# A change to a kernel

A Trainium2 kernel in raw Bass. Each change is traced through the code before it is run; then its result is given, and at the end why.

## The inputs

From the reference program:

~~~python
D_MODEL = 1024
BATCH = 1
SEQ = 256
DEPTH = 2
DEC_BATCH = 8
DEC_SEQ = 1
PAST_LEN = 1024
PAGE_SIZE = 128
N_POOL_LAYERS = (DEPTH + 1) // 2
N_NSA_LAYERS = DEPTH // 2
POOL_WINDOWS = (2, 4, 8, 16)
N_POOL_GROUPS = len(POOL_WINDOWS)
POOL_GROUP = D_MODEL // N_POOL_GROUPS
POOL_BUF = max(POOL_WINDOWS) - 1
N_HEADS = 16
HEAD_DIM = D_MODEL // N_HEADS
N_KV_HEADS = 4
GQA = N_HEADS // N_KV_HEADS
CMP_BLOCK = 32
SLC_BLOCK = 64
SLC_TOPK = 16
WINDOW = 512
Q_BLOCK = 64
N_BRANCH = 3
KV_W = N_KV_HEADS * HEAD_DIM
Q_W = N_HEADS * HEAD_DIM
NSA_IN_COLS = Q_W + 6 * KV_W + N_BRANCH * N_HEADS
FORCE_BONUS = 1000.0
D_FF = 3584
N_EXPERTS = 8
TOP_K = 2
EPS = 1e-6
NEG = -1e30
kernel_name = 'pool_nsa_hybrid_decode_step'
_drawn_inputs = setup_inputs
def setup_inputs(seed: int = 0) -> dict:
    key = jax.random.key(seed)
    k = jax.random.split(key, 24)
    f32 = jnp.float32
    n_pages = PAST_LEN // PAGE_SIZE
    n_used = DEC_BATCH * n_pages
    n_phys = n_used + n_used // 4
    win_buf = min(WINDOW, PAST_LEN)
    def nrm(kk, shape, s):
        return jax.random.normal(kk, shape, f32) * s
    page_table = jax.random.permutation(k[5], n_phys)[:n_used].astype(jnp.int32).reshape(DEC_BATCH, n_pages)
    return {
        'x_prompt': nrm(k[0], (BATCH, SEQ, D_MODEL), 1.0),
        'x_sample': nrm(k[1], (DEC_BATCH, DEC_SEQ, D_MODEL), 1.0),
        'state_pool': nrm(k[2], (N_POOL_LAYERS, DEC_BATCH, POOL_BUF, D_MODEL), 1.0),
        'cache_kv': nrm(k[3], (N_NSA_LAYERS, n_phys, PAGE_SIZE, 4, N_KV_HEADS, HEAD_DIM), 1.0),
        'state_win': nrm(k[4], (N_NSA_LAYERS, DEC_BATCH, win_buf, 2, N_KV_HEADS, HEAD_DIM), 1.0),
        'page_table': page_table,
        'norm_mix': 1.0 + nrm(k[6], (DEPTH, D_MODEL), 0.05),
        'w_pool': nrm(k[7], (N_POOL_LAYERS, N_POOL_GROUPS, POOL_GROUP, POOL_GROUP), POOL_GROUP ** -0.5),
        'pool_scale': 0.5 + nrm(k[8], (N_POOL_LAYERS, D_MODEL), 0.05),
        'w_nsa_in': nrm(k[9], (N_NSA_LAYERS, D_MODEL, NSA_IN_COLS), D_MODEL ** -0.5),
        'w_cmp_k': (1.0 + nrm(k[10], (N_NSA_LAYERS, CMP_BLOCK, N_KV_HEADS), 0.1)) / CMP_BLOCK,
        'w_cmp_v': (1.0 + nrm(k[11], (N_NSA_LAYERS, CMP_BLOCK, N_KV_HEADS), 0.1)) / CMP_BLOCK,
        'w_nsa_out': nrm(k[12], (N_NSA_LAYERS, Q_W, D_MODEL), Q_W ** -0.5),
        'norm_ffn': 1.0 + nrm(k[13], (DEPTH, D_MODEL), 0.05),
        'w_ffn_gate': nrm(k[14], (N_POOL_LAYERS, D_MODEL, D_FF), D_MODEL ** -0.5),
        'w_ffn_up': nrm(k[15], (N_POOL_LAYERS, D_MODEL, D_FF), D_MODEL ** -0.5),
        'w_ffn_down': nrm(k[16], (N_POOL_LAYERS, D_FF, D_MODEL), D_FF ** -0.5),
        'w_router': nrm(k[17], (N_NSA_LAYERS, D_MODEL, N_EXPERTS), D_MODEL ** -0.5),
        'w_moe_gate': nrm(k[18], (N_NSA_LAYERS, N_EXPERTS, D_MODEL, D_FF), D_MODEL ** -0.5),
        'w_moe_up': nrm(k[19], (N_NSA_LAYERS, N_EXPERTS, D_MODEL, D_FF), D_MODEL ** -0.5),
        'w_moe_down': nrm(k[20], (N_NSA_LAYERS, N_EXPERTS, D_FF, D_MODEL), D_FF ** -0.5),
        'norm_final': 1.0 + nrm(k[21], (D_MODEL,), 0.05),
    }
def setup_inputs(seed=0):
    import zlib
    import numpy as np
    out = dict(_drawn_inputs(seed))
    spreads = {}
    factors = {'w_cmp_k': 8.0, 'w_cmp_v': 6.163}
    for name, (base, spread) in spreads.items():
        noise = np.random.default_rng([zlib.crc32(name.encode()), seed]).standard_normal(out[name].shape)
        drawn = base * np.exp(spread * noise) if base else spread * noise
        out[name] = __import__('jax').numpy.asarray(drawn.astype(out[name].dtype))
    for name, factor in factors.items():
        out[name] = (out[name] * factor).astype(out[name].dtype)
    return out
~~~

## The kernel

This version passes the check below. Parts that the changes do not touch are left out, as marked.

~~~python
from contextlib import ExitStack
import numpy as np
import concourse.bass as bass
from concourse import mybir
F32 = mybir.dt.float32
I32 = mybir.dt.int32
U32 = mybir.dt.uint32
ALU = mybir.AluOpType
ACT = mybir.ActivationFunctionType
AX = mybir.AxisListType.X
P = 128
D = 1024
NC = D // P
TP = 256
TS = 8
# ... lines 16 to 20 left out
NH, NKV, GQA, HD = 16, 4, 4, 64
# ... lines 22 to 25 left out
NPAGE = PAST // PAGE
# ... lines 27 to 35 left out
NE = 8
FG = 512
NG = DFF // FG
FS = FG // P
NSLOT = 7
TILE = NC * FG
TT = T // 3
CT = 32
NT = 3
BAND0 = P + POOL_BUF + 1
BAND = BAND0 + P + 2 * TS
CAP = NT * CT
ITEM_TILES = (3, 2, 3, 3, 2, 3, 3, 2)
LT = ITEM_TILES[-1]
# ... lines 50 to 55 left out
LOOP0 = NE - 1
# ... lines 57 to 59 left out
PART_AT = (0, 2048)
PART_W = (512, 384)
PART_R = (4, 3)
HW = sum(PART_W)
SLOPES = np.exp2(-8.0 * np.arange(1, NH + 1, dtype=np.float32) / NH).astype(np.float32)
def constants():
# ... lines 66 to 68 left out
    out["ident"] = np.eye(P)
# ... lines 70 to 111 left out
    before = np.zeros((P, TS))
    before[TS:] = np.repeat(np.eye(TS), POOL_BUF, axis=0) * np.tile(np.arange(POOL_BUF) >= POOL_BUF + 1 - w, TS)[:, None] / w
    return np.concatenate([full[:P, :BAND0], full[P:, P:], own, before], axis=1)
def const_columns():
    at, cols = 0, {}
    for name, a in constants().items():
        cols[name] = (at, a.shape[1])
        at += a.shape[1]
    return cols, at
class Steps:
    def __init__(self, eng, sem):
        self.eng, self.sem, self.n, self.per, self.it = eng, sem, 0, 0, None
    def __call__(self, ins):
        ins.then_inc(self.sem, 1)
        self.n += 1
    def settle(self):
        if self.it is None:
            self.eng.wait_ge(self.sem, self.n)
        else:
            self.eng.wait_ge(self.sem, self.it * self.per + self.n)
# ... lines 132 to 140 left out
def build(nc, x_prompt, x_sample, state_pool, cache_kv, state_win, page_table, norm_mix, w_pool, pool_scale,
# ... lines 142 to 146 left out
    with ctx:
        def sb(name, shape, dt=F32):
            return ctx.enter_context(nc.sbuf_tensor(name, shape, dt))
        def sem(name):
            return ctx.enter_context(nc.semaphore(name))
        mm = nc.tensor.matmul
        tr = nc.tensor.transpose
        Q_SLOT0 = (DENSE_TILES + 3) % NSLOT
        cols, n_const = const_columns()
        n_const -= 4 * BAND
        cst = sb("cst", [P, n_const])
        def K(name, rows=P):
            a, n = cols[name]
            return cst[0:rows, a:a + n]
        ident = K("ident")
# ... lines 162 to 179 left out
        banks = ctx.enter_context(nc.psum_tensor("banks", [P, 8, 512], F32))
        def carve(base, *sizes):
            out, at = [], 0
            for n in sizes:
                out.append(base[:, at:at + n])
                at += n
            assert at <= base.shape[1], (at, base.shape)
# ... lines 187 to 237 left out
        PT = [arena[:, at:at + 512] for at in (0, 512, 6 * T, 10 * T)]
# ... lines 239 to 252 left out
        msg = msg_f.rearrange("p (t n) -> p t n", t=NT)
        mh = mh_f.rearrange("p (t n) -> p t n", t=NT)
# ... lines 255 to 272 left out
        consts_in, vecs_in, xin, xsin, states_in, wpool_in, band_in, small_in, wcmp_in = (
            sem(n) for n in ("consts_in", "vecs_in", "xin", "xsin", "states_in", "wpool_in", "band_in", "small_in",
                             "wcmp_in"))
        tile_in = [sem(f"tile_in{s}") for s in range(NK)]
        kv_in = [sem(f"kv_in{k}") for k in range(12)]
        stage_in = [sem(f"stage_in{i}") for i in range(3)]
        stored, rows_moved = sem("stored"), sem("rows_moved")
        g_in, rows_ready = sem("g_in"), sem("rows_ready")
        xt_ps, xt_act, xt_dve, tok_sums, tok_root, vec_ps, vec_sb, wkT_ps, wkT_sb, wb_ready = (
            sem(n) for n in ("xt_ps", "xt_act", "xt_dve", "tok_sums", "tok_root", "vec_ps", "vec_sb", "wkT_ps", "wkT_sb",
                             "wb_ready"))
        sq_ready, sq_added, ms_ready, rms_ready, h_ready = (sem(n) for n in (
            "sq_ready", "sq_added", "ms_ready", "rms_ready", "h_ready"))
        band_ready, pool_ps, pool_act, pool_dve, mixed, pool_added = (sem(n) for n in ("band_ready", "pool_ps", "pool_act", "pool_dve", "mixed", "pool_added"))
        gu_ps, silu_done, hid_done, down_ps, ffn_added = (sem(n) for n in (
            "gu_ps", "silu_done", "hid_done", "down_ps", "ffn_added"))
        proj_ps, gate_scaled, proj_dve, nat_ps, nat_act, nat_dve, gates_ps, gate_e, gates_ready = (sem(n) for n in (
            "proj_ps", "gate_scaled", "proj_dve", "nat_ps", "nat_act", "nat_dve", "gates_ps", "gate_e", "gates_ready"))
        qz_zero, qz_ready, cp_ready, vcp_ps, vcp_sb, rep_ps, vcz_ready, cs_ps, cs_in, cs_exp, cs_w = (
            sem(n) for n in ("qz_zero", "qz_ready", "cp_ready", "vcp_ps", "vcp_sb", "rep_ps", "vcz_ready", "cs_ps",
                             "cs_in", "cs_exp", "cs_w"))
        kt_ps, kt_act, kt_dve, sc_done, comp_ps, comp_read, picked_all, xc_ps, kc_act, kc_dve, kc_used = (sem(n) for n in (
            "kt_ps", "kt_act", "kt_dve", "sc_done", "comp_ps", "comp_read", "picked_all", "xc_ps", "kc_act", "kc_dve", "kc_used"))
        dec_max, dec_exp, imp_in, imp_ps, gd_ps, dec_sum, dec_scaled, cr_sb, vd_ps = (sem(n) for n in (
            "dec_max", "dec_exp", "imp_in", "imp_ps", "gd_ps", "dec_sum", "dec_scaled", "cr_sb", "vd_ps"))
        ps_ps, ps_in, ps_max, ps_exp, pw_ready, pt_ps, pt_sb, pv_done, o_sb = (sem(n) for n in (
            "ps_ps", "ps_in", "ps_max", "ps_exp", "pw_ready", "pt_ps", "pt_sb", "pv_done", "o_sb"))
# ... lines 300 to 307 stand in the diff
        od_nat, odt_ps = sem("od_nat"), sem("odt_ps")
        xw_ready, rt_ps, xn_norm = sem("xw_ready"), sem("rt_ps"), sem("xn_norm")
        rows_sb, xg_in, xe_half = sem("rows_sb"), sem("xg_in"), sem("xe_half")
        ident_in = sem("ident_in")
        dve_steps, filled, wq_ready = sem("dve_steps"), sem("filled"), sem("wq_ready")
        KV_TILE0 = DENSE_TILES
        Q_TILE0 = KV_TILE0 + 3
        O_TILE0 = Q_TILE0 + 2
        assert O_TILE0 + 2 == USES_BEFORE * NSLOT
        N_PROJ = 21
        ROUNDS = 12
        def slot_view(s, shape):
            if shape == "up":
                return ring[:, s, :].rearrange("p (c f) -> p c f", c=NC)
            return ring[:, s, :].rearrange("p (q n) -> p q n", q=FS)
        def extra(s):
# ... lines 324 to 335 left out
        ring_f = ring[:, :, :].rearrange("p s n -> p (s n)")
        def expert_view(kind, k):
            if kind != DOWN:
                return ring_f[:, 4 * HW * k:4 * HW * (k + 1)]
            part, q = divmod(k, 4)
            n = PART_R[part] * D
            at = part * 4 * PART_R[0] * D + q * n
            return ring_f[:, at:at + n]
        def used(i, kind, k):
            return i * EXPERT_TILES + (kind * NK + k + 1)
        def tiles_before(i):
            if isinstance(i, int):
                return sum(ITEM_TILES[:i])
            return i * LT + (sum(ITEM_TILES[:LOOP0]) - LOOP0 * LT)
        def part_tiles_before(i):
# ... lines 351 to 363 stand in the diff
            return 16 * (TS if VALUE_CHUNK[k] < NPAGE else 1) + (part_value(k // 2) if k % 2 == 0 else 0)
        GCOL = QW + 6 * KVW
        w_in_v = w_nsa_in[0].rearrange("(c p) n -> p c n", p=P)
        block = ctx.enter_context(nc.Block())
        @block.sync
        def _(sp):
            sp.dma_start(cst[:, 0:2 * P], consts[:, 0:2 * P]).then_inc(ident_in, 16)
            sp.dma_start(x_nat, x_prompt[0].rearrange("(j p) d -> p j d", p=P)).then_inc(xin, 16)
            sp.dma_start(samp[0:TS, :], x_sample.rearrange("b q d -> (b q) d")).then_inc(xsin, 16)
            sp.dma_start(band_f, consts[:, n_const:]).then_inc(band_in, 16)
            for n, v in enumerate((norm_mix[0], norm_mix[1], norm_ffn[0], norm_ffn[1], norm_final, pool_scale[0])):
                sp.dma_start(vec_rows[8 * n:8 * n + 8, :], v.rearrange("(c p) -> c p", p=P)).then_inc(vecs_in, 16)
            sp.dma_start(samp[TS:P, :], state_pool[0].rearrange("b j d -> (b j) d")).then_inc(states_in, 16)
            for g in range(4):
                sp.dma_start(wpool[:, g], w_pool[0, g].rearrange("(c p) e -> p c e", p=P)).then_inc(wpool_in, 16)
            sp.dma_start(g_row[0:TS, :], bc(norm_mix[0], 0, TS)).then_inc(g_in, 16)
            sp.dma_start(g_row[96:P, :], bc(norm_mix[0], 0, 32)).then_inc(g_in, 16)
            def load_pages(b, half, dst, c0, c1, done):
                for n in range(4):
                    at = b * NPAGE + half * 4 + n
                    pid = sp.value_load(pages[0:1, at:at + 1], min_val=0, max_val=cache_kv.shape[1] - 1)
# ... lines 385 to 395 left out
            def value_chunk(k):
                c = VALUE_CHUNK[k]
                dst = vchunk[k].rearrange("p (b n) -> p b n", b=TS)
                if c < NPAGE:
                    for b in range(TS):
                        at = b * NPAGE + c
                        pid = sp.value_load(pages[0:1, at:at + 1], min_val=0, max_val=cache_kv.shape[1] - 1)
                        src = cache_kv[0, bass.ds(pid, 1)].rearrange("o t s k d -> (o t) (s k d)")
                        sp.dma_start(dst[:, b], src[:, 3 * KVW:4 * KVW]).then_inc(kv_in[k], 16)
                else:
                    rows = slice(P * (c - NPAGE), P * (c - NPAGE + 1))
                    sp.dma_start(dst, state_win[0, :, rows, 1].rearrange("b p k d -> p b (k d)")).then_inc(kv_in[k], 16)
# ... lines 408 to 469 left out
            def expert_tile(i, kind, k, weights):
                if kind == UP:
                    sp.wait_ge(tile_used, used(i, GATE, k))
                elif kind == DOWN:
                    sp.wait_ge(tile_used, used(i, UP, min(k + 1, NK - 1)))
                elif not isinstance(i, int) or i > 0:
                    sp.wait_ge(tile_used, (i - 1) * EXPERT_TILES + (DOWN * NK + k + 1))
# ... lines 477 to 495 left out
            def chosen(i):
                return sp.value_load(items[0:1, i:i + 1] if isinstance(i, int) else items[0:1, bass.ds(i, 1)],
                                     min_val=0, max_val=NR * NE - 1)
            sp.wait_ge(table_ready, 1)
            for i in range(1, LOOP0):
# ... lines 501 to 503 left out
            with sp.Fori(LOOP0, count) as i:
# ... lines 505 to 515 left out
        def _(gp):
# ... lines 517 to 542 left out
            for j in range(2):
                rows = slice(j * P, (j + 1) * P)
                gp.dma_start(new_kv_prompt[0, 0, rows].rearrange("t s k d -> t (s k d)"), kvn[:, j, 0:4 * KVW]
                             ).then_inc(stored, 16)
                gp.dma_start(new_win_prompt[0, 0, rows].rearrange("t s k d -> t (s k d)"), kvn[:, j, 4 * KVW:]
# ... lines 548 to 561 left out
            def fetch_rows(i, nt):
                gp.wait_ge(rows_sb, i + 1)
                gp.wait_ge(xe_ps, i + 1)
                gp.indirect_dma_start(out=xg[0:CT * nt, :], out_offset=None, in_=h_rows,
                                      in_offset=bass.IndirectOffsetOnAxis(ap=rows_of[0:CT * nt, 0:1], axis=0)
                                      ).then_inc(xg_in, 16)
            gp.wait_ge(stored, 16 * 10)
            for i in range(LOOP0):
                fetch_rows(i, ITEM_TILES[i + 1])
            gp.wait_ge(xg_in, 16 * LOOP0)
            gp.dma_start(g_final[0:TT, :], bc(norm_final, 0, TT)).then_inc(xg_in, 16)
        @block.tensor
        def _(pe):
# ... lines 575 to 588 left out
            for c in range(NC):
                for j in range(2):
                    tr(banks[:, c, j * P:(j + 1) * P], x_nat[:, j, c * P:(c + 1) * P], ident)
                tr(banks[:, c, TP:T], samp[0:TS, c * P:(c + 1) * P], ident[0:TS, 0:TS]).then_inc(xt_ps, 1)
            pe.wait_ge(vecs_in, 6 * 16)
            pe.wait_ge(xt_dve, 1)
            tr(banks[:, 0, 0:48], vec_rows[:, :], ident[0:48, 0:48]).then_inc(vec_ps, 1)
            pe.wait_ge(band_ready, 1)
            for c in (1, 2, 3, 4, 5, 6, 7, 0):
# ... lines 598 to 603 left out
                mm(banks[:, c, 0:BAND0], x_nat[:, 0, c * P:(c + 1) * P], band[:, c // 2, 0:BAND0],
                   start=True, stop=False, skip_group_check=True)
            pe.wait_ge(band_ready, 3)
            pe.wait_ge(states_in, 16)
            def pool_chunk(c):
                mm(banks[:, c, P:TP], x_nat[:, 1, c * P:(c + 1) * P], band[:, c // 2, BAND0:BAND0 + P],
                   start=False, stop=False, skip_group_check=True)
                mm(banks[:, c, TP:T + TS], samp[:, c * P:(c + 1) * P], band[:, c // 2, BAND0 + P:],
                   start=False, stop=True, skip_group_check=True).then_inc(pool_ps, 1)
# ... lines 613 to 688 left out
            for n in range(N_PROJ):
# ... lines 690 to 696 left out
                if n == N_PROJ - 1:
                    pe.wait_ge(small_in, 3 * 16)
                    w, rows = w_gates[:, :, :], 48
                else:
# ... lines 701 to 703 left out
                    w, rows = slot_view(t % NSLOT, "up"), P
                for c in range(NC):
# ... lines 706 to 711 left out
                    else:
                        at = c * FG + (n - 12) % GQA * P
                        lhs = wq[(n - 12) // GQA][:, at:at + P]
                    last = mm(banks[0:rows, n % 4, 0:T], lhs, hT[:, c], start=(c == 0), stop=(c == NC - 1))
                last.then_inc(proj_ps, 1)
            pe.wait_ge(cp_ready, 3)
            for a in range(2):
                last = tr(banks[0:NCMP_P, 7, P * a:P * (a + 1)], vcp[:, a, :], ident)
            last.then_inc(vcp_ps, 1)
            pe.wait_ge(proj_dve, 12)
            for w in range(9):
                j, quad = divmod(w, 3)
                rows = P if j < 2 else TS
# ... lines 725 to 728 left out
                for c in range(4):
                    last = tr(banks[0:rows, 4 + w % 4, c * P:(c + 1) * P], zkv[:, 4 * quad + c, j * P:j * P + rows],
                              ident)
# ... lines 732 to 734 left out
            for j in range(3):
                rows = P if j < 2 else TS
                last = tr(banks[0:rows, 5, 48 * j:48 * (j + 1)], gz[0:48, j * P:j * P + rows], ident[0:48, 0:48])
# ... lines 738 to 740 left out
            for b in range(TS):
                last = tr(banks[:, b // 4, P * (b % 4):P * (b % 4 + 1)],
                          cmp_rows[:, 2 * b:2 * b + 2].rearrange("p m d -> p (m d)"), ident)
# ... lines 744 to 746 left out
            for r, kind in enumerate((KS_, KW_)):
                for a in range(2):
                    mm(banks[:, 3, TS * r:TS * (r + 1)], qa[:, a], zkv[:, 2 * kind + a, TP:T],
                       start=(r == 0 and a == 0), stop=(a == 1), skip_group_check=True)
            pe.wait_ge(nat_act, 5)
            pe.wait_ge(gate_e, 1)
            def prompt_compressed():
                pe.wait_ge(kc_dve, 8)
                for a in range(2):
                    for g in range(GQA):
                        last = mm(banks[32 * g:32 * (g + 1), 1, 256 * a:256 * (a + 1)], kcz_cols[:, a], qT[:, a, g, 0:TP],
                                  start=True, stop=True, skip_group_check=True)
                last.then_inc(cs_ps, 1)
            def prompt_compressed_rows():
                pe.wait_ge(cr_sb, 1)
                for n in range(4):
                    last = tr(banks[:, 1, P * n:P * (n + 1)], pc_turned[:, P * n:P * (n + 1)], ident)
                last.then_inc(cs_ps, 1)
            def compressed_scores():
                pe.wait_ge(kc_act, 4)
                pe.wait_ge(kc_dve, 4)
                for j in range(2):
                    for a in range(2):
                        for i in range(4):
                            b, rows = 2 * i + j, slice(32 * i, 32 * (i + 1))
                            last = mm(banks[rows, 3, 32:32 + NCMP_D], qz[:, a, b, rows], kcT[b // 4][:, b % 4, a],
                                      start=False, stop=(j == 1 and a == 1), skip_group_check=True)
                last.then_inc(kc_used, 1)
            def key_round(r):
# ... lines 776 to 778 left out
                for i in range(4):
                    if r:
                        pe.wait_ge(kt_dve if i % 2 else kt_act, 2 * (r - 1) + i // 2 + 1)
                    for c in range(4):
                        last = tr(banks[:, 4 + i, P * c:P * (c + 1)], kpart[p][:, i, c, P * a:P * (a + 1)], ident)
                    last.then_inc(kt_ps, 1)
            def score_round(r):
# ... lines 786 to 795 left out
                for i in range(4):
                    rows = slice(32 * i, 32 * (i + 1))
                    last = mm(banks[rows, piece, :], qz[:, a, 2 * i + j, rows], KT[:, r % 2, i], start=(j == 0 and a == 0),
                              stop=(j == 1 and a == 1), skip_group_check=True)
# ... lines 800 to 820 left out
            for i in range(2):
                last = tr(banks[:, 7, P * i:P * (i + 1)], pcp_f[:, P * i:P * (i + 1)], ident)
# ... lines 823 to 838 left out
            def prompt_transposes(pair):
                m, a, g, i = where(pair)
                for k2 in range(2):
# ... lines 842 to 845 left out
                    for r in range(2):
                        for t in range(i + 1):
                            at = (r * (i + 1) + t) * P
                            last = tr(banks[:, 2 + k2, at:at + P], PR[:, n % 8, r, t * P:(t + 1) * P], ident)
                    last.then_inc(pt_ps, 1)
            def prompt_values(pair):
                m, a, g, i = where(pair)
                if i == 0:
                    if m >= 2:
                        pe.wait_ge(o_sb, m - 1)
                    mm(banks[:, m % 2, 0:TP], vcz[:, m], pcT, start=True, stop=False, skip_group_check=True)
                pe.wait_ge(pt_sb, 2 * pair + 2)
                for r, kind in enumerate((VS_, VW_)):
                    for t in range(i + 1):
                        for k2 in range(2):
                            half = slice(HD * k2, HD * (k2 + 1))
                            at = (r * (i + 1) + t) * P
                            c0 = kind * KVW + (2 * a + k2) * HD
                            last = mm(banks[half, m % 2, i * P:(i + 1) * P], kvn[:, t, c0:c0 + HD],
                                      PT[(2 * pair + k2) % 4][:, at:at + P], start=False, stop=(r == 1 and t == i),
                                      skip_group_check=True)
                            if r == 1 and t == i:
                                last.then_inc(pv_done, 1)
            def compressed_value_rows():
                for b in range(TS):
                    x, z = divmod(b, 2)
                    for a in range(2):
                        last = mm(banks[32 * x:32 * (x + 1), 6, KVW * z + P * a:KVW * z + P * (a + 1)],
                                  vcT[b // 4][:, b % 4, a], ident, start=True, stop=True, skip_group_check=True)
                last.then_inc(pdt_ps, 1)
            def compressed_weight_columns():
                pe.wait_ge(imp_in, 1)
                for x in range(4):
                    last = mm(banks[32 * x:32 * (x + 1), 3, 0:32], sc_c, ident[:, 32 * x:32 * (x + 1)],
                              start=True, stop=True, skip_group_check=True)
                last.then_inc(pdt_ps, 1)
            def selected_weight_columns():
                pe.wait_ge(dec_scaled, 1)
                for c in range(8):
                    last = tr(banks[:, c // 4, (c % 4) * P:(c % 4 + 1) * P], sc_s[:, c * P:(c + 1) * P], ident)
                    if c % 4 == 3:
                        last.then_inc(pdt_ps, 1)
            def window_weight_columns():
                pe.wait_ge(dec_scaled, 2)
                for c in range(4):
                    last = tr(banks[:, 7, c * P:(c + 1) * P], sc_w[:, c * P:(c + 1) * P], ident)
                last.then_inc(pdt_ps, 1)
            def own_weight_columns():
                pe.wait_ge(pdt_sb, 6)
                for r in range(2):
                    last = tr(banks[0:TS, 7, P * r:P * (r + 1)], pn[:, r, :], ident)
                last.then_inc(pdt_ps, 1)
            def decode_values(k):
                outs = [banks[32 * x:32 * (x + 1), 6, :] for x in range(4)]
                cols = [slice(32 * x, 32 * (x + 1)) for x in range(4)]
                if k == 0:
                    pe.wait_ge(pdt_sb, 5)
                    for x in range(4):
                        mm(outs[x], PcT[cols[x], :], vcn[cols[x]], start=True, stop=False, skip_group_check=True)
                if k == VALUE_CHUNK.index(NPAGE):
                    pe.wait_ge(pdt_sb, 6)
                if k < 12:
# ... lines 908 to 910 left out
                    for x in range(4):
                        last = mm(outs[x], prob[:, cols[x]], vchunk[k][:, 512 * x:512 * (x + 1)], start=False, stop=False,
                                  skip_group_check=True)
                    last.then_inc(vd_ps, 1)
                else:
                    pe.wait_ge(pdt_sb, 7)
                    for r, kind in enumerate((VS_, VW_)):
                        for z in range(2):
                            for x in range(4):
                                last = mm(banks[cols[x], 6, KVW * z:KVW * (z + 1)], PnT[0:TS, r, cols[x]],
                                          kvs[0:TS, kind * KVW:(kind + 1) * KVW], start=False, stop=(r == 1),
                                          skip_group_check=True)
                    last.then_inc(vd_ps, 1)
            def decode_outputs():
                pe.wait_ge(od_nat, 1)
                for n in range(4):
                    last = tr(banks[:, 7, P * n:P * (n + 1)], odn[:, P * n:P * (n + 1)], ident)
# ... lines 928 to 952 left out
            def after_out(c):
# ... lines 954 to 956 left out
                for j in range(NTC):
                    last = mm(banks[0:TT, 7, NE * j:NE * (j + 1)], xw[:, c, j * TT:(j + 1) * TT], router[:, c, :],
                              start=(c == 0 and j == 0), stop=(c == NC - 1), skip_group_check=True)
# ... lines 960 to 968 left out
                for j in range(NTC):
                    last = tr(banks[0:TT, 1 + j, (c % 4) * P:(c % 4 + 1) * P], xw[:, c, j * TT:(j + 1) * TT], ident)
# ... lines 971 to 985 left out
            for j in range(NTC):
                last = tr(banks[0:TT, 0, j * P:(j + 1) * P], rms[:, j * TT:(j + 1) * TT], ident)
# ... lines 988 to 997 left out
            def gather(nt):
                cap = CT * nt
# ... lines 1000 to 1005 left out
                last.then_inc(xe_ps, 1)
            def rows_of_next(i):
                pe.wait_ge(P_ready, i + 2)
                for j in range(NTC):
                    for t in range(LT):
                        for hf in range(2):
                            q = 2 * hf + t
                            last = mm(banks[CT * q:CT * (q + 1), 4, :], Pm[0:TT, j, CT * t:CT * (t + 1)],
                                      xn[0:TT, j, 512 * hf:512 * (hf + 1)], start=(j == 0), stop=(j == NTC - 1),
                                      skip_group_check=True)
                last.then_inc(xe_ps, 1)
            def turn_next(i):
                pe.wait_ge(rows_sb, i * 1 + 1)
                for b in range(4):
                    last = tr(banks[:, 5, P * b:P * (b + 1)], xg[:, P * b:P * (b + 1)], ident)
                last.then_inc(xe_ps, 1)
            def turn_rows(i, nt):
                cap = CT * nt
                pe.wait_ge(xg_in, i * 16 + 16)
                for c in range(NC):
                    last = tr(banks[:, 4 + c // 4, (c % 4) * cap:(c % 4 + 1) * cap],
                              xg[0:cap, c * P:(c + 1) * P], ident[0:cap, 0:cap])
                last.then_inc(xe_ps, 1)
            keep_clock(2, 4)
            pe.wait_ge(xn_act, 5)
            pe.wait_ge(xn_dve, 1)
            pe.wait_ge(P_ready, 1)
            gather(ITEM_TILES[0])
            mm(banks[:, 5, 0:P], ones, ident, start=True, stop=True).then_inc(so_ps, NC)
# ... lines 1035 to 1055 stand in the diff
                    if c == 0 and not first:
                        pe.wait_ge(xe_sb, i * 2 + 2)
                    wait_expert_tile(pe, i, GATE, c)
                    for t in range(nt):
                        last = products(GATE, c, t, expert_view(GATE, c))
                        if c == NC - 1 and t < nt - 1:
                            last.then_inc(mgu_ps, 1)
                    last.then_inc(tile_used, 1)
                    if not first:
                        scatter(i - 1, before, c)
            def up_stage(i, first, nt, after):
                for c in range(NC):
                    wait_expert_tile(pe, i, UP, c)
                    for t in range(nt):
                        if c == 0:
                            pe.wait_ge(msilu, tiles_before(i) + (t + 1))
# ... lines 1072 to 1079 stand in the diff
                            pe.wait_ge(so_added, i * NC + NC)
                        pe.wait_ge(G_ready, i + 1)
                        if isinstance(i, int):
                            pe.wait_ge(P_ready, i + 2)
                            for j in range(NTC):
                                last = mm(banks[0:CT * after, 6, 400:401], Pm[0:TT, j, 0:CT * after],
                                          K("token", TT)[:, j:j + 1], start=(j == 0), stop=(j == NTC - 1))
                        for j in range(NTC):
                            last = mm(banks[0:CT * nt, 7, j * TT:(j + 1) * TT], Gm[0:TT, j, 0:CT * nt], ident[0:TT, 0:TT],
                                      start=True, stop=True)
                        last.then_inc(gt_ps, 1)
                    if c == 3 and not isinstance(i, int):
                        rows_of_next(i)
            def down_products(k, nt, places):
                part, q4 = divmod(k, 4)
                w = expert_view(DOWN, k).rearrange("p (r n) -> p r n", n=D)
                for r in range(PART_R[part]):
# ... lines 1097 to 1123 stand in the diff
                        turn_rows(i, after)
                    if k == 3 and not isinstance(i, int):
                        turn_next(i)
                    if not isinstance(i, int) and k < 6:
                        if k == 5:
                            pe.wait_ge(xe_sb, i * 2 + 4)
                        rows_of_x(k)
            def scatter(i, nt, c):
                if c == 0:
                    pe.wait_ge(gt_sb, i + 1 if isinstance(i, int) else i * 2 + (2 - LOOP0))
                    pe.wait_ge(yn_sb, i + 1 if isinstance(i, int) else i * 2 + (2 - LOOP0))
                if c >= 2:
                    pe.wait_ge(so_added, i * NC + (NC + c - 1))
                for q in range(4):
                    at = c * P + CT * q
                    last = mm(banks[CT * q:CT * (q + 1), 6 + c % 2, 0:T], ynat[0:CT * nt, at:at + CT], GT[0:CT * nt, :],
                              start=True, stop=True, skip_group_check=True)
                last.then_inc(so_ps, 1)
            def rows_of_x(w):
                j, hf = divmod(w, 2)
                for c in range(4):
                    mm(banks[0:TT, w, c * P:(c + 1) * P], xT[:, 4 * hf + c, j * TT:(j + 1) * TT], ident,
                       start=(c == 0), stop=(c == 3), skip_group_check=True)
            def item(i, first, nt, before, after):
                gate_stage(i, first, nt, before)
                up_stage(i, first, nt, after)
                down_stage(i, nt, after)
            for i in range(LOOP0):
                item(i, i == 0, ITEM_TILES[i], ITEM_TILES[i - 1], ITEM_TILES[i + 1])
            pe.wait_ge(table_ready, 1)
            count = pe.value_load(n_items[0:1, 0:1], min_val=NE, max_val=MAXI)
            with pe.Fori(LOOP0, count) as i:
                item(i, False, LT, NT, LT)
                keep_clock(1, 7)
                pe.wait_ge(gt_sb, i * 2 + (2 - LOOP0))
                pe.wait_ge(yn_sb, i * 2 + (1 - LOOP0))
            for j in range(NTC):
                mm(banks[0:TT, 2 * j, :], GT[0:64, j * TT:(j + 1) * TT], ynat[0:64, 0:512],
                   start=False, stop=True, skip_group_check=True).then_inc(yt_ps, 1)
                mm(banks[0:TT, 2 * j + 1, :], GT2[64:P, j * TT:(j + 1) * TT], ynat[64:P, 512:1024],
                   start=False, stop=True, skip_group_check=True).then_inc(yt_ps, 1)
        @block.scalar
        def _(act):
# ... lines 1167 to 1187 left out
            for c in range(5, NC):
                act.wait_ge(xt_ps, c + 1)
                nc.scalar.copy(xT[:, c], banks[:, c, 0:T]).then_inc(xt_act, 1)
# ... lines 1191 to 1205 left out
            for w in range(0, 9, 2):
# ... lines 1207 to 1209 left out
                nc.scalar.copy(dst, banks[0:(P if j < 2 else TS), 4 + w % 4, :]).then_inc(nat_act, 1)
# ... lines 1211 to 1214 left out
            for dst, x in ((kcT[0], 0), (vcT[0], 1)):
                for hf in range(2):
                    v = banks[HD * hf:HD * (hf + 1), 0, :].rearrange("p (b n s a k) -> p b a n s k", b=4, n=16, s=2, a=2)
                    for k2 in range(2):
                        nc.scalar.copy(dst[HD * k2:HD * (k2 + 1), :, :, 16 * hf:16 * (hf + 1)], v[:, :, :, :, x, k2]
                                       ).then_inc(kc_act, 1)
            for r in range(ROUNDS):
                for i in (0, 2):
# ... lines 1223 to 1225 left out
                    nc.scalar.copy(KT[:, r % 2, i], banks[:, 4 + i, :]).then_inc(kt_act, 1)
                if r == 0:
                    act.wait_ge(cs_ps, 1)
                    nc.scalar.copy(pc_turned, banks[:, 1, :]).then_inc(cr_sb, 1)
# ... lines 1230 to 1239 left out
            nc.scalar.copy(pcT, banks[:, 7, 0:TP]).then_inc(pdt_sb, 1)
            act.wait_ge(pdt_ps, 2)
            nc.scalar.copy(vcn, banks[:, 6, :].rearrange("p (z n) -> p z n", z=2)).then_inc(pdt_sb, 1)
            act.wait_ge(pdt_ps, 3)
            nc.scalar.copy(PcT, banks[:, 3, 0:32]).then_inc(pdt_sb, 1)
            for q in range(2):
                act.wait_ge(pdt_ps, q + 4)
                nc.scalar.copy(hT[:, 2 + 2 * q:4 + 2 * q, 0:2 * P], banks[:, q, :].rearrange("p (m n) -> p m n", m=2)
# ... lines 1248 to 1250 left out
            for p in range(18):
# ... lines 1252 to 1259 left out
                if p >= 2:
                    width = 2 * P * (p % 2 + 1)
                    for q in (2 * p - 4, 2 * p - 3):
# ... lines 1263 to 1265 left out
                        nc.scalar.copy(PT[q % 4][:, 0:width], banks[:, 2 + q % 2, 0:width]).then_inc(pt_sb, 1)
                if p == 3:
                    act.wait_ge(pdt_ps, 6)
                    nc.scalar.copy(PwT_f, banks[:, 7, :]).then_inc(pdt_sb, 1)
                if p == 5:
                    act.wait_ge(pdt_ps, 7)
                    nc.scalar.copy(PnT_f[0:TS, :], banks[0:TS, 7, 0:2 * P]).then_inc(pdt_sb, 1)
                if p == 14:
                    act.wait_ge(vd_ps, 13)
                    nc.scalar.copy(odn, banks[:, 6, :]).then_inc(od_nat, 1)
            def rows_out(hf, j):
                nc.scalar.copy(xn[0:TT, j, 512 * hf:512 * (hf + 1)], banks[0:TT, 1 + j, :]).then_inc(xn_act, 1)
# ... lines 1278 to 1291 left out
            def xe_copies(nt, first=False):
                cap = CT * nt
                for hf in range(2):
                    if first:
                        act.wait_ge(xe_ps if hf else xe_half, 1)
                    nc.scalar.copy(xe[:, 4 * hf:4 * hf + 4, 0:cap],
                                   banks[:, 4 + (3 if first else 1) * hf, 0:4 * cap].rearrange("p (c s) -> p c s", c=4)).then_inc(xe_sb, 1)
            xe_copies(ITEM_TILES[0], True)
            def item(i, nt, after):
                for t in range(nt):
                    if t < nt - 1:
                        act.wait_ge(mgu_ps, part_tiles_before(i) + (t + 1))
                    else:
                        act.wait_ge(tile_used, used(i, GATE, NK - 1))
                    for part in range(2):
                        a = PART_W[0] * part
                        last = fn(msg[:, t, a:a + PART_W[part]], banks[:, 2 * t + part, 0:PART_W[part]], ACT.Silu)
                    last.then_inc(msilu, 1)
                if not isinstance(i, int):
                    fn(y_rms[0:TT, 0:1], eps[0:TT, 0:1], ACT.Sqrt)
                if isinstance(i, int):
                    act.wait_ge(gt_ps, i + 1)
                    act.wait_ge(xg_in, i * 16)
                    nc.scalar.copy(rows_of[0:CT * after, :], banks[0:CT * after, 6, 400:401]).then_inc(rows_sb, 1)
# ... lines 1316 to 1327 stand in the diff
                else:
                    act.wait_ge(xe_ps, i * 2 + (LOOP0 + 3 - 2 * LOOP0))
                    turned = banks[:, 5, :].rearrange("p (c h s) -> p c h s", c=4, h=2)
                    for hf in range(2):
                        nc.scalar.copy(xe[:, 4 * hf:4 * hf + 4, 0:CT * LT], turned[:, :, hf]).then_inc(xe_sb, 1)
                act.wait_ge(tile_used, i * EXPERT_TILES + EXPERT_TILES)
                for hf in range(2):
                    if hf and not isinstance(i, int):
                        act.wait_ge(gt_sb, i * 2 + (2 - LOOP0))
                    last = nc.scalar.copy(ynat[0:64, 512 * hf:512 * (hf + 1)], banks[64 * hf:64 * (hf + 1), 6, :])
                    if hf == 0 and not isinstance(i, int):
                        last.then_inc(yn_sb, 1)
                if nt == 3:
                    for h in range(4):
                        q = (h + 2) % 4
                        last = nc.scalar.copy(ynat[64:96, 256 * h:256 * (h + 1)], banks[CT * q:CT * (q + 1), 7, 0:256])
                last.then_inc(yn_sb, 1)
            for i in range(LOOP0):
                item(i, ITEM_TILES[i], ITEM_TILES[i + 1])
            act.wait_ge(table_ready, 1)
            count = act.value_load(n_items[0:1, 0:1], min_val=NE, max_val=MAXI)
            with act.Fori(LOOP0, count) as i:
                item(i, LT, LT)
# ... lines 1351 to 1358 left out
        def _(dve):
# ... lines 1360 to 1469 left out
            def compress_prompt():
                dve.wait_ge(proj_dve, 4)
                for s, kind in enumerate((KC_, VC_)):
                    for a in range(2):
                        at = (2 * s + a) * TP
                        step(tt(sc_s[:, at:at + TP].rearrange("p (n c) -> p n c", n=NCMP_P),
# ... lines 1476 to 1508 left out
            for a in range(2):
                for k2 in range(2):
                    at = qz0 + a * TS * P + (2 * a + k2) * GQA
                    base = arena[HD * k2:HD * (k2 + 1), at:at + GQA]
# ... lines 1513 to 1776 left out
            def places(code, nt):
                cap = CT * nt
                for j in range(NTC):
                    last = ts(Pm[R, j, 0:cap], K("iota_s", TT)[:, 0:cap], posc[R, j, bass.ds(code, 1)], None, ALU.is_equal)
                last.then_inc(P_ready, 1)
            for j in range(NTC):
                last = ts(Pm[R, j, 0:CT * ITEM_TILES[0]], K("iota_s", TT)[:, 0:CT * ITEM_TILES[0]], posc[R, j, 0:1], rs3[R, j:j + 1],
                          ALU.is_equal, ALU.mult)
            last.then_inc(P_ready, 1)
# ... lines 1786 to 1825 left out
            def code_of(i):
                return dve.value_load(items[0:1, i:i + 1] if isinstance(i, int) else items[0:1, bass.ds(i, 1)],
                                      min_val=0, max_val=NR * NE - 1)
            def weighted_places(code, nt):
                cap = CT * nt
                for j in range(NTC):
                    last = ts(Gm[R, j, 0:cap], K("iota_s", TT)[:, 0:cap], posc[R, j, bass.ds(code, 1)],
                              gxc[R, j, bass.ds(code, 1)], ALU.is_equal, ALU.mult)
                last.then_inc(G_ready, 1)
            dve.wait_ge(xe_ps, 1)
            for j in range(NTC):
                ts(xn[R, j], xn[R, j], rs3[R, j:j + 1], None, ALU.mult).then_inc(xn_norm, 1)
            def scattered(i):
                for c in range(NC):
                    dve.wait_ge(so_ps, i * NC + (NC + c + 1))
                    tt(xT[:, c], banks[:, 6 + c % 2, 0:T], xT[:, c], ALU.add).then_inc(so_added, 1)
            def item(i, first, nt, after):
                if not first:
                    scattered(i - 1)
                weighted_places(code_of(i), nt)
                places(code_of(i + 1), after)
                dve.wait_ge(gt_ps, i + 1)
                if not isinstance(i, int):
# ... lines 1849 to 1865 stand in the diff
            for i in range(LOOP0):
                item(i, i == 0, ITEM_TILES[i], ITEM_TILES[i + 1] if i + 1 < LOOP0 else LT)
            count = dve.value_load(n_items[0:1, 0:1], min_val=NE, max_val=MAXI)
            with dve.Fori(LOOP0, count) as i:
                item(i, False, LT, LT)
            dve.wait_ge(xg_in, 16 * (LOOP0 + 1))
            for j in range(NTC):
                dve.wait_ge(rms_ready, 4 + j)
                step(V.reciprocal(y_rstd[R, j:j + 1], y_rms[R, j:j + 1]))
                step.settle()
                stt(yout[R, j].rearrange("p (h d) -> p h d", h=2), banks[R, Y_PAIRS[j]:Y_PAIRS[j] + 2, :],
                    y_rstd[R, j:j + 1], g_final[R, :].rearrange("p (h d) -> p h d", h=2), ALU.mult, ALU.mult).then_inc(y_ready, 1)
INPUTS = ["x_prompt", "x_sample", "state_pool", "cache_kv", "state_win", "page_table", "norm_mix", "w_pool",
          "pool_scale", "w_nsa_in", "w_cmp_k", "w_cmp_v", "w_nsa_out", "norm_ffn", "w_ffn_gate", "w_ffn_up",
          "w_ffn_down", "w_router", "w_moe_gate", "w_moe_up", "w_moe_down", "norm_final"]
# ... lines 1881 to 1899 left out
~~~

## The check

Each version is built for the chip and then run in the instruction-level simulator with its race detector on. The run must end, and the outputs must be finite and agree with the reference within bounds. A version can fail by a data race, a semaphore race, a deadlock, NaN or inf, wrong values, a read of memory that it has not written, or a refusal by the build. The simulator fills memory that was never written with NaN and refuses most reads of bytes that still belong to an earlier tile.

## Change 1, to the kernel above

~~~diff
--- before.py
+++ after.py
@@ -300,8 +300,8 @@
         pdt_ps, pdt_sb, od_sb, wo_ps, wo_added = (sem(n) for n in ("pdt_ps", "pdt_sb", "od_sb", "wo_ps", "wo_added"))
         xn_ps, xn_act, xn_dve, lg_ps, top_gap, top_exp, sel_ready, pos_ps, table_ready = (sem(n) for n in (
             "xn_ps", "xn_act", "xn_dve", "lg_ps", "top_gap", "top_exp", "sel_ready", "pos_ps", "table_ready"))
-        P_ready, G_ready, xe_ps, xe_sb, tile_used, mgu_ps, msilu, mhid, mt_ps, mt_sb = (sem(n) for n in (
-            "P_ready", "G_ready", "xe_ps", "xe_sb", "tile_used", "mgu_ps", "msilu", "mhid", "mt_ps", "mt_sb"))
+        P_ready, G_ready, xe_ps, xe_sb, tile_used, mgu_ps, msilu, mhid, mt_sb = (sem(n) for n in (
+            "P_ready", "G_ready", "xe_ps", "xe_sb", "tile_used", "mgu_ps", "msilu", "mhid", "mt_sb"))
         gt_ps, gt_sb, yn_sb, so_ps, so_added, yt_ps, y_ready, y_stored = (sem(n) for n in (
             "gt_ps", "gt_sb", "yn_sb", "so_ps", "so_added", "yt_ps", "y_ready",
             "y_stored"))
@@ -351,13 +351,17 @@
             if isinstance(i, int):
                 return 2 * sum(n - 1 for n in ITEM_TILES[:i])
             return i * (2 * (LT - 1)) + 2 * (sum(n - 1 for n in ITEM_TILES[:LOOP0]) - LOOP0 * (LT - 1))
+        def turned_before(i):
+            if isinstance(i, int):
+                return 2 * sum(ITEM_TILES[:i])
+            return i * (2 * LT) + 2 * (sum(ITEM_TILES[:LOOP0]) - LOOP0 * LT)
         def moe_source(weights, kind, k):
             w = weights[kind]
             if kind != DOWN:
                 return w.rearrange("(c p) f -> p c f", p=P)[:, k]
             part, q = divmod(k, 4)
             rows = w[PART_AT[part]:PART_AT[part] + 4 * PART_W[part]]
-            return rows.rearrange("(q p r) n -> p q (r n)", q=4, r=PART_R[part])[:, q]
+            return rows.rearrange("(j p r) n -> p j (r n)", j=4, r=PART_R[part])[:, q]
         def part_value(p):
             return 16 * (16 if p < 4 else 4)
         def chunk_value(k):
@@ -1035,21 +1039,14 @@
             def products(kind, c, t, w):
                 for part in range(2):
                     for q in range(4):
-                        at = PART_AT[part] + PART_W[part] * q
+                        cols = w[:, PART_AT[part]:PART_AT[part] + 4 * PART_W[part]]
                         last = mm(banks[CT * q:CT * (q + 1), 2 * t + part, 0:PART_W[part]], xe[:, c, CT * t:CT * (t + 1)],
-                                  w[:, at:at + PART_W[part]], start=(c == 0), stop=(c == NC - 1), skip_group_check=True)
+                                  cols.rearrange("p (j s e) -> p s j e", j=4, s=4)[:, q], start=(c == 0), stop=(c == NC - 1),
+                                  skip_group_check=True)
                 return last
-            def turn_hidden(i, t):
-                pe.wait_ge(mhid, tiles_before(i) + (t + 1))
-                for part in range(2):
-                    for r in range(PART_R[part]):
-                        a = PART_W[0] * part
-                        last = tr(banks[:, 2 * t + part, P * r:P * (r + 1)],
-                                  msg[:, t, a + r:a + PART_W[part]:PART_R[part]], ident)
-                last.then_inc(mt_ps, 1)
             def gate_stage(i, first, nt, before):
                 if not first:
-                    pe.wait_ge(mt_sb, tiles_before(i))
+                    pe.wait_ge(mt_sb, turned_before(i))
                 for c in range(NC):
                     if first and c % 4 == 0:
                         pe.wait_ge(xe_sb, c // 4 + 1)
@@ -1072,8 +1069,6 @@
                         last = products(UP, c, t, expert_view(UP, c))
                         if c == NC - 1 and t < nt - 1:
                             last.then_inc(mgu_ps, 1)
-                        if c == NC - 1 and t == 1 and nt == 3:
-                            turn_hidden(i, 0)
                     last.then_inc(tile_used, 1)
                     if c == 2:
                         if not first:
@@ -1097,27 +1092,26 @@
                     for n in range(4 * places[0], 4 * places[1]):
                         place, q = divmod(n, 4)
                         t, h = (q % 2, 2 * (q // 2) + place) if place < 2 else (2, (q + 2) % 4)
-                        at = PART_W[0] * part + P * r + CT * q4
+                        at = PART_W[0] * part + CT * (PART_R[part] * q4 + r)
                         last = mm(banks[CT * q:CT * (q + 1), 6 + place // 2, 256 * (place % 2):256 * (place % 2 + 1)],
                                   mh[:, t, at:at + CT], w[:, r, 256 * h:256 * (h + 1)],
                                   start=(k == 0 and r == 0 and place != 1), stop=(k == NK - 1 and r == PART_R[1] - 1),
                                   skip_group_check=True)
                 return last
             def down_stage(i, nt, after):
-                for t in range(nt):
-                    if t or nt == 2:
-                        turn_hidden(i, t)
                 if isinstance(i, int):
                     pe.wait_ge(rows_sb, i + 1)
                 pe.wait_ge(gt_sb, i + 1 if isinstance(i, int) else i * 2 + (1 - LOOP0))
-                pe.wait_ge(mt_sb, tiles_before(i) + 2)
+                pe.wait_ge(mt_sb, turned_before(i) + 2)
                 for k in range(NK):
                     wait_expert_tile(pe, i, DOWN, k)
                     if k == 0 and nt == 3:
                         down_products(k, nt, (0, 2))
-                        pe.wait_ge(mt_sb, tiles_before(i) + 3)
+                        pe.wait_ge(mt_sb, turned_before(i) + 3)
                         last = down_products(k, nt, (2, 3))
                     else:
+                        if k == 4:
+                            pe.wait_ge(mt_sb, turned_before(i) + 2 * nt)
                         last = down_products(k, nt, (0, nt))
                     last.then_inc(tile_used, 1)
                     if k == 3 and isinstance(i, int):
@@ -1316,12 +1310,6 @@
                 else:
                     act.wait_ge(xe_ps, i * 2 + (LOOP0 + 2 - 2 * LOOP0))
                     nc.scalar.copy(xg[:, 0:512], banks[:, 4, :]).then_inc(rows_sb, 1)
-                for t in range(nt):
-                    act.wait_ge(mt_ps, tiles_before(i) + (t + 1))
-                    for part in range(2):
-                        a = PART_W[0] * part
-                        last = nc.scalar.copy(mh[:, t, a:a + PART_W[part]], banks[:, 2 * t + part, 0:PART_W[part]])
-                    last.then_inc(mt_sb, 1)
                 if isinstance(i, int):
                     act.wait_ge(xe_ps, i + 2)
                     xe_copies(after)
@@ -1849,17 +1837,26 @@
                     V.memset(GT[CT * LT:CAP, :], 0.0)
                     V.tensor_copy(GT2[64:P, :], banks[0:64, 7, 0:T])
                 V.tensor_copy(GT[0:CT * nt, :], banks[0:CT * nt, 7, 0:T]).then_inc(gt_sb, 1)
+                def hidden(t, part):
+                    a, w = PART_W[0] * part, PART_W[part]
+                    tt(msg[:, t, a:a + w], msg[:, t, a:a + w], banks[:, 2 * t + part, 0:w], ALU.mult).then_inc(mhid, 1)
+                def turn(t, part, n):
+                    a, w = PART_W[0] * part, PART_W[part]
+                    dve.wait_ge(mhid, turned_before(i) + n)
+                    V.transpose(mh[:, t, a:a + w].rearrange("p (j r s) -> p j r s", j=4, s=CT),
+                                msg[:, t, a:a + w].rearrange("p (j f r) -> p j r f", j=4, f=CT)).then_inc(mt_sb, 1)
                 for t in range(nt):
                     dve.wait_ge(msilu, tiles_before(i) + (t + 1))
                     if t < nt - 1:
                         dve.wait_ge(mgu_ps, part_tiles_before(i) + (nt + t))
                     else:
                         dve.wait_ge(tile_used, used(i, UP, NK - 1))
-                    for part in range(2):
-                        a = PART_W[0] * part
-                        last = tt(msg[:, t, a:a + PART_W[part]], msg[:, t, a:a + PART_W[part]],
-                                  banks[:, 2 * t + part, 0:PART_W[part]], ALU.mult)
-                    last.then_inc(mhid, 1)
+                    hidden(t, 0)
+                    turn(t, 0, t + 1)
+                for t in range(nt):
+                    hidden(t, 1)
+                for t in range(nt):
+                    turn(t, 1, nt + t + 1)
                 if not isinstance(i, int):
                     dve.wait_ge(tile_used, i * EXPERT_TILES + EXPERT_TILES)
                     V.tensor_copy(ynat[64:P, 512:1024], banks[64:P, 6, :]).then_inc(gt_sb, 1)
~~~

### Trace

1. The diff, hunk by hunk.
 - Semaphores: `mt_ps` is dropped; `mhid` and `mt_sb` stay.
 - New `turned_before(i)`, twice the tile count; `moe_source` renames q to j in its pattern.
 - `products`: the moving operand becomes `cols...[:, q]` of shape [P, 4, W/4]; `turn_hidden` (PE transposes into banks 2t+part) is removed; the gate wait is on `turned_before(i)`.
 - `up_stage`: the early `turn_hidden(i, 0)` is removed.
 - `down_products`: the column offset in `mh` changes.
 - `down_stage`: transposes are removed; waits on `mt_sb` become +2, +3, and +2*nt at k == 4.
 - ACT: the copies banks -> `mh` are removed, with their `mt_ps` waits.
 - DVE: `hidden(t, part)` and `turn(t, part, n)` are added, with `mhid` and `mt_sb` counted per part.

2. Does the layout still agree? `cols` part 0: f = 0 + 512j + 128q + e, with e < 128, placed at partition 32q+slot, column 128j+e. `turn` reads it as "(j f r)", f=32, r=4, so e = 4f' + r. The 32x32 transpose puts it at partition 32q+f', column 128j + 32r + slot. The weight index is then 512j + 4(32q+f') + r. `moe_source` gives row 512j + 4p + r with p = 32q+f'. `down_products` reads at 32*(4*q4 + r). All agree. Part 1: W=384, R=3, e < 96, f = 2048 + 384j + 3(32q+f') + r; the column offset is 512 + 32(3j + r). It agrees as well.

3. Are the new operands legal? The moving operand is 3-D against a 2-D output; `mm(outs[x], PcT[cols[x], :], vcn[cols[x]], ...)` already does this, since `vcn` is written from a "p z n" view. `V.transpose` has SBUF source and destination, three free dims (4, R, 32), both sides made of 32x32 blocks; the Trainium skill's Vector page describes exactly independently transposed 32x32 blocks. The Trainium skill does not say whether 4-byte elements are taken; nothing printed forbids them. A small build risk remains.

4. Do the counters match? Item 0, nt=3: `hidden(0,0)` takes `mhid` to 1 and `turn(0,0)` waits 1; then 2, 3; the three part-1 products give 4, 5, 6, and `turn(t,1)` waits 4, 5, 6. `mt_sb` ends at 6 = `turned_before(1)`. Item 1, nt=2: base 6, ends 10. At i=7: 7*4 + 2*(19-14) = 38 = 2*19. The loop adds 4 each trip. No count is unreachable, and increments of each semaphore come from one in-order engine.

5. Can ACT overwrite `msg` while a turn reads it? Item i+1's Silu follows its gate matmuls, which follow `pe.wait_ge(mt_sb, turned_before(i))`, taken in that item as all turns of the previous item. That wait closes it. Can a turn overwrite `mh` while PE reads it? The next item's turn follows `mgu_ps` or `tile_used` of the next UP stage, which PE completes after the previous down products. Ordered.

6. Does `down_products` read `mh` too early? k 0..3 is part 0. With nt=3: places 0 and 1 after +2, tile 2 after +3. With nt=2, +2 covers both. k=4 starts part 1 behind `turned_before(i) + 2 * nt`. The RAW side is covered.

7. What else did the removed waits order? The old `mt_sb` at +2/+3 meant both parts of each tile had been multiplied, transposed and copied out, so banks 0..5 were free of readers. The new +3 means only the `turn(t, 0)` instructions are complete. `hidden(t, 1)`, which reads `banks[:, 2 * t + part, 0:w]`, is issued after `turn(2,0)`. Which PE instruction writes banks 1, 3 or 5 before k == 4?

8. Item 0, nt=3, after=2. `hidden(2,1)` reads bank 5, columns 0:384, all partitions. On PE at k=3, after the down products, `if k == 3 and isinstance(i, int):` calls `turn_rows(i, after)`. It writes `banks[:, 4 + c // 4, (c % 4) * cap:...]`: c = 4..7 write bank 5, columns 0:256, on partitions 0..127. The wait for +6 comes only at k == 4, one step later.

9. Does another wait order them? `turn_rows` waits `xg_in` 16, raised by the gather, which waits `rows_sb` 1 and `xe_ps` 1. ACT raises `rows_sb` after `gt_ps` 1; neither chain contains a DVE product. `gt_sb` is raised by DVE before any `hidden`. `wait_expert_tile` is omitted in print, but the printed DOWN loads wait on `tile_used`, raised by PE. `rows_sb` follows Silu only. Nothing printed leads from `hidden(2,1)` to PE before k == 4. The DVE read and the PE write on bank 5 are thus unordered, on the same bytes. The Trainium skill's PSUM page makes any two engines on one bank and quadrant at once a collision, and its rule is to semaphore-guard PSUM by bank and quadrant.

10. The loop items, nt=2. `hidden(0,1)` reads bank 1 and `hidden(1,1)` bank 3. PE waits +2 (part 0 only), then at k=1 `rows_of_x(1)` writes bank 1 and at k=3 `rows_of_x(3)` writes bank 3, both before k=4's wait. The `xe_sb` wait stands only at k == 5. The same hole occurs a second time. `rows_of_x(0)` on bank 0 and `rows_of_x(2)` on bank 2 are covered by +2. `rows_of_next` uses bank 4 with nt=2, which has no hidden reader.

11. Weighing. Layout, counters, `msg` and `mh` hold. The missing order exists on every schedule: item 0 has it on bank 5, loop items on banks 1 and 3. In time DVE probably finishes earlier, so values might come out right, but a detector that goes by semaphore order should report the pair. Build refusal of the transpose is the lesser risk. The forecast is a data race, met first between `hidden(2, 1)` and `turn_rows`.

Verdict before the run: it fails with a data race (chance of passing: 12 in 100).

### Result

The version failed with a data race.

~~~text
PsumBankConflict: PSUM bank conflict (core 0): PE WRITE(banks) and the earlier DVE READ(banks) both use PSUM bank 5, partitions 0-31, and nothing orders them: the earlier instruction is DVE instruction #600 and engine PE is only synchronized with DVE instructions through #597.
Prior Instruction I-14399 : DVE TensorTensor out=[dt.float32@arena_set+8256:[[15800, 128], [1, 384]]] in=[dt.float32@arena_set+8256:[[15800, 128], [1, 384]], dt.float32@banks_set+2560:[[4096, 128], [1, 384]]] op=AluOpType.mult  update:S[mhid]++1
Current Instruction I-7126 :  PE Matmult out=[dt.float32@banks_set+2560:[[4096, 128], [1, 64]]] in=[dt.float32@cst_set:[[2888, 64], [1, 64]], dt.float32@arena_set+14632:[[15800, 64], [1, 128]]] start_tensor_calc=True stop_tensor_calc=True is_transpose=True tile_size=(64, 128) tile_position=(0, 0) 
~~~

## Trying a fix

Steps 7 to 10 found it. DVE #600 is `hidden(2, 1)`, reading `banks_set+2560`, bank 5; I-7126 is the first bank 5 transpose of `turn_rows`. PE's `mt_sb` wait for +3 reaches #597, `turn(2, 0)`. Both `turn_rows` and the loop's `rows_of_x(1)` and `rows_of_x(3)` need the part 1 products counted first.

~~~diff
--- before.py
+++ after.py
@@ -1116,7 +1116,10 @@
                     last.then_inc(tile_used, 1)
                     if k == 3 and isinstance(i, int):
+                        pe.wait_ge(mhid, turned_before(i) + 2 * nt)
                         turn_rows(i, after)
                     if k == 3 and not isinstance(i, int):
                         turn_next(i)
+                    if not isinstance(i, int) and k == 1:
+                        pe.wait_ge(mhid, turned_before(i) + 2 * nt)
                     if not isinstance(i, int) and k < 6:
                         if k == 5:
~~~

`mhid` reaches `turned_before(i) + 2 * nt` only when all products have read their banks, so bank 5 in item 0 and banks 1 and 3 in the loop are free before PE writes them. Those products wait for Silu, `mgu_ps` and UP counts of `tile_used`, never for a DOWN product, so no cycle arises. The remaining risk is a fault in the part 1 transposes or in the loop that the early stop hid; a pass is likelier. Chance of passing: 77 in 100.

The patched version passed the check.

The pass confirms the order for bank 5 and for the loop's banks 1 and 3, though neither wait was tested alone, and the patched version was not run on a chip. It cures the fault but is wider than needed: at k == 1 only `hidden(0, 1)` matters, and with nt = 2 `turn_rows` meets no product's bank. The forecast's "never for a DOWN product" holds within one item; the products of every later item, in the loop or before it, follow earlier DOWN counts.

## Why change 1 failed

The deciding rule is on the Trainium skill's PSUM page: a semaphore has to order two engines that use one bank and quadrant, whether or not they touch the same bytes. Before the change, `mt_sb` counted a tile only when both parts had been copied out, and the PE transposes themselves waited on `mhid`. A chip would be harmed if the accesses overlap in time (not run).

The trace in hindsight. The forecast was right. Steps 7 to 9 decided it, and step 8 names the pair that was reported. One phrase is false: step 9, "`rows_sb` follows Silu only"; that copy also waits on `gt_ps` and `xg_in`, as the same step partly says, and the conclusion stands. Step 9 rested partly on the left-out `wait_expert_tile`; the first run settles that nothing there ordered the pair. Step 3 left the DVE transpose and the 3-D moving operand open, the latter resting on the unprinted shape of `vcn`; the build accepted both. The second hole, in step 10, was not reported, since the first run stopped earlier; in the patched version `rows_of_x(1)` and `rows_of_x(3)` follow a wait on `mhid` for all the item's products.

To carry over. When a semaphore that counted whole tiles is split to count parts, list every later access by another engine to the PSUM banks that the old count freed, not just the consumers of the data, and check that each is ordered, by a count or through another wait, after the last read of its bank in the quadrants that it uses.
